# A change to a kernel

A Trainium2 kernel in Tile. Each change is traced through the code before it is run; then its result is given, and at the end why.

## The inputs

From the reference program:

~~~python
D_MODEL = 2048
BATCH = 1
SEQ = 256
DEPTH = 1
GRID_W = 64
CTX_LEN = 256
NA_HEADS = 8
NA_HEAD_DIM = 128
NA_WIDTH = NA_HEADS * NA_HEAD_DIM
NA_KH_MAX = 8
NA_KW = 16
FT_GROUPS = 4
FT_GROUP_DIM = 128
FT_WIDTH = FT_GROUPS * FT_GROUP_DIM
POOL_WINDOWS = (2, 4, 8, 16)
POOL_GROUP_DIM = 128
POOL_WIDTH = len(POOL_WINDOWS) * POOL_GROUP_DIM
SC_WIDTH = 512
SC_CONV = 3
N_BRANCH = 4
IN_WIDTH = 3 * NA_WIDTH + FT_WIDTH + POOL_WIDTH + 3 * SC_WIDTH
D_FF = 256 * math.ceil(8 * D_MODEL / (3 * 256))
N_MOD = 6
RMS_EPS = 1e-6
kernel_name = 'hybrid_natten_fnet_pool_shortconv_dit'
_drawn_inputs = setup_inputs
def setup_inputs(seed: int = 0) -> dict:
    key = jax.random.key(seed)
    ks = jax.random.split(key, 32)
    f32 = jnp.float32
    L = DEPTH
    D = D_MODEL
    def nrm(k, shape, scale):
        return jax.random.normal(k, shape, f32) * scale
    return {
        'x': nrm(ks[0], (BATCH, SEQ, D), 1.0),
        'c': nrm(ks[1], (BATCH, D), 1.0),
        'ctx': nrm(ks[2], (BATCH, CTX_LEN, D), 1.0),
        'c_ctx': nrm(ks[3], (D,), 1.0),
        'w_mod': nrm(ks[4], (L, D, N_MOD * D), D ** -0.5),
        'b_mod': nrm(ks[5], (L, N_MOD * D), 0.01),
        'norm1_w': 1.0 + nrm(ks[6], (L, D), 0.05),
        'w_in': nrm(ks[7], (L, D, IN_WIDTH), D ** -0.5),
        'q_norm_w': 1.0 + nrm(ks[8], (L, NA_HEAD_DIM), 0.05),
        'k_norm_w': 1.0 + nrm(ks[9], (L, NA_HEAD_DIM), 0.05),
        'rpb': nrm(ks[10], (L, NA_HEADS, 2 * NA_KH_MAX - 1, 2 * NA_KW - 1), 0.5),
        'w_pool': nrm(ks[11], (L, len(POOL_WINDOWS), POOL_GROUP_DIM, POOL_GROUP_DIM), POOL_GROUP_DIM ** -0.5),
        'pool_scale': 1.0 + nrm(ks[12], (L, POOL_WIDTH), 0.05),
        'conv_w': nrm(ks[13], (L, SC_CONV, SC_WIDTH), SC_CONV ** -0.5),
        'w_gate': nrm(ks[14], (L, N_BRANCH, D, D), D ** -0.5),
        'w_pa': nrm(ks[15], (L, NA_WIDTH, D), NA_WIDTH ** -0.5),
        'w_pb': nrm(ks[16], (L, FT_WIDTH, D), FT_WIDTH ** -0.5),
        'w_pc': nrm(ks[17], (L, POOL_WIDTH, D), POOL_WIDTH ** -0.5),
        'w_pd': nrm(ks[18], (L, SC_WIDTH, D), SC_WIDTH ** -0.5),
        'w_o': nrm(ks[19], (L, D, D), D ** -0.5),
        'norm2_w': 1.0 + nrm(ks[20], (L, D), 0.05),
        'w_ffn_gate': nrm(ks[21], (L, D, D_FF), D ** -0.5),
        'w_ffn_up': nrm(ks[22], (L, D, D_FF), D ** -0.5),
        'w_ffn_down': nrm(ks[23], (L, D_FF, D), D_FF ** -0.5),
    }
def setup_inputs(seed=0):
    import zlib
    import numpy as np
    out = dict(_drawn_inputs(seed))
    spreads = {}
    factors = {'ctx': 2.671,
     'b_mod': 2.836,
     'q_norm_w': 8.0,
     'k_norm_w': 8.0,
     'rpb': 5.824,
     'pool_scale': 4.224,
     'norm2_w': 2.701}
    for name, (base, spread) in spreads.items():
        noise = np.random.default_rng([zlib.crc32(name.encode()), seed]).standard_normal(out[name].shape)
        drawn = base * np.exp(spread * noise) if base else spread * noise
        out[name] = jnp.asarray(drawn.astype(out[name].dtype))
    for name, factor in factors.items():
        out[name] = (out[name] * factor).astype(out[name].dtype)
    return out
~~~

## The kernel

This version passes the check below.

~~~python
from contextlib import ExitStack, nullcontext
import concourse.bass as bass
import concourse.tile as tile
from concourse import mybir
from concourse.masks import make_identity
from concourse._compat import with_exitstack
F32 = mybir.dt.float32
F32R = mybir.dt.float32r
AF = mybir.ActivationFunctionType
ALU = mybir.AluOpType
AX = mybir.AxisListType
PSUM = bass.MemoryType.PSUM
P = 128
D = 2048
S = 256
NT = S // P
KT = D // P
INW = 5632
FF = 5632
NH = 8
GRID_W = 64
FG_LEAD = 4
LEFT = 6
WIN = 5 * 31 + GRID_W
ROWS = S // GRID_W
EPS = 1e-6
HALF = S + 2
LOAD_AT = 8
NORM2_AHEAD = 300
WO_TAIL = 8
NRAW = 5
NMRAW = 5
LAG = 3
NU = 34
CHUNKS = (1, 1, 2, 4, 4, 4)
R_C, R_CC, R_N1, R_N2, R_QN, R_KN, R_PS, R_CV, R_END = 0, 16, 32, 48, 64, 65, 66, 70, 82
@with_exitstack
def block_kernel(ctx: ExitStack, tc: tile.TileContext, t_in, out):
    nc = tc.nc
    x_d, ctx_d = t_in["x"], t_in["ctx"]
    w_mod, w_in = t_in["w_mod"], t_in["w_in"]
    const = ctx.enter_context(tc.tile_pool(name="const", bufs=1))
    up = ctx.enter_context(tc.tile_pool(name="up", bufs=1))
    wp = ctx.enter_context(tc.tile_pool(name="wp", bufs=1))
    sm = ctx.enter_context(tc.tile_pool(name="sm", bufs=1))
    psa = ctx.enter_context(tc.tile_pool(name="psa", bufs=4, space=PSUM))
    pst = ctx.enter_context(tc.tile_pool(name="pst", bufs=4, space=PSUM))
    def U(name, dtype=F32):
        return up.tile([P, 1024], dtype, tag="u", name=name, bufs=NU)
    def half(name, dtype=F32):
        return sm.tile([P, 512], dtype, tag="half", name=name, bufs=4)
    def acc_ps(name):
        return psa.tile([P, 512], F32, tag="acc", name=name)
    def tr_ps(name):
        return pst.tile([P, 512], F32, tag="tr", name=name)
    def raw_tile(name):
        return wp.tile([P, 1024], F32, tag="raw", name=name, bufs=NRAW)
    def mod_tile(name):
        return wp.tile([P, 1024], F32, tag="mraw", name=name, bufs=NMRAW)
    def split(src, name, shape, roomy=False):
        n = 1
        for s_ in shape:
            n *= s_
        assert n <= 1024
        if roomy:
            hi, lo = U(name + "h", F32R), U(name + "l", F32R)
        else:
            hi = wp.tile([P, 1024], F32R, tag="hi", name=name + "h", bufs=3)
            lo = wp.tile([P, 1024], F32R, tag="lo", name=name + "l", bufs=3)
        if len(shape) == 2:
            hv = hi[:, :n].rearrange("p (a b) -> p a b", a=shape[0])
            lv = lo[:, :n].rearrange("p (a b) -> p a b", a=shape[0])
        else:
            hv, lv = hi[:, :n], lo[:, :n]
        state["act"] = nc.scalar.copy(hv, src)
        state["dve"] = nc.vector.tensor_tensor(lv, src, hv.bitcast(F32), ALU.subtract)
        return hv, lv
    def mm3(ps, xh, xl, wh, wl, first, last):
        nc.tensor.matmul(ps, lhsT=xh, rhs=wh, start=first, stop=False)
        nc.tensor.matmul(ps, lhsT=xh, rhs=wl, start=False, stop=False)
        state["pe"] = nc.tensor.matmul(ps, lhsT=xl, rhs=wh, start=False, stop=last)
        state["pes"].append(state["pe"])
    def gemm(xT, w, row0, nk, col0, name, tail=1, inside=(), lead=1):
        pieces = []
        ps = [acc_ps(f"{name}_ps{t}") for t in range(NT)]
        for k0 in range(0, nk, 2):
            raw = raw_tile(f"{name}_w{k0}")
            rv = raw.rearrange("p (k f) -> p k f", k=2)
            r = row0 + k0 * P
            nc.sync.dma_start(
                rv, w[r:r + 2 * P, col0:col0 + 512].rearrange("(k p) f -> p k f", p=P))
            pump()
            wh, wl = split(rv, f"{name}_{k0}", (2, 512),
                           k0 + 2 * tail >= nk and tail > 1 or 6 <= k0 < 2 * lead)
            pieces += [(k0 + j, wh[:, j, :], wl[:, j, :]) for j in range(2)]
            next_step()
            if k0 == 4:
                for do in inside:
                    do()
            if k0 < 2 * lead - 2:
                continue
            if k0 == 2 * lead - 2 and lead > 1:
                tiles = [(p_, t) for t in range(NT) for p_ in pieces]
                pieces = []
            elif k0 + 2 * tail < nk:
                tiles = [(p_, t) for p_ in pieces for t in range(NT)]
                pieces = []
            elif k0 == nk - 2:
                tiles = [(p_, t) for t in range(NT) for p_ in pieces]
            else:
                continue
            for (kt, h_, l_), t in tiles:
                xh, xl = xT(kt)
                sl = slice(t * P, (t + 1) * P)
                mm3(ps[t], xh[:, sl], xl[:, sl], h_, l_, kt == 0, kt == nk - 1)
        return ps
    def tsplit(hi, lo, src):
        nc.scalar.copy(hi, src)
        nc.vector.tensor_tensor(lo, src, hi.bitcast(F32), ALU.subtract)
    steps = []
    jobs = []
    state = {"tick": 0, "hold": True, "pes": []}
    def behind(*sets):
        stack = ExitStack()
        for key in sets:
            stack.enter_context(tc.issue_after(evicted[key].ins))
        return stack
    def pin(engine):
        return tc.issue_after(state[engine].ins)
    def pump():
        state["tick"] += 3
        if state["tick"] >= 5:
            state["tick"] -= 5
            if jobs and not state["hold"]:
                jobs.pop(0)()
    def next_step():
        if steps:
            steps.pop(0)()
    packA = sm.tile([R_END, P], F32, name="packA")
    nc.sync.dma_start(packA, t_in["packA"])
    xtok = {}
    def load_tokens(which, src):
        for t in range(NT):
            for hf in range(2):
                xtok[which, t, hf] = U(f"{which}_tok{t}{hf}")
                state["load"] = nc.sync.dma_start(xtok[which, t, hf],
                                                  src[t * P:(t + 1) * P, hf * 1024:(hf + 1) * 1024])
    load_tokens("x", x_d)
    packB = sm.tile([96, P], F32, name="packB")
    nc.sync.dma_start(packB, t_in["packB"])
    ident = const.tile([P, P], F32, name="ident")
    make_identity(nc, ident)
    ones = const.tile([P, P], F32R, name="ones")
    nc.vector.tensor_scalar(ones, ident, 0.0, 1.0, ALU.mult, ALU.add)
    mhalf = const.tile([P, 1], F32, name="mhalf")
    nc.gpsimd.memset(mhalf, -0.5)
    colA = const.tile([P, R_END], F32, name="colA")
    colB = const.tile([P, 96], F32, name="colB")
    pt = tr_ps("ps_colA")
    nc.tensor.transpose(pt[:, :R_END], packA, ident[:R_END, :R_END])
    nc.vector.tensor_copy(colA, pt[:, :R_END])
    cs = const.tile([P, 2, KT], F32, name="cs")
    sg = sm.tile([P, 2 * KT], F32, name="sg")
    nc.scalar.activation(sg, colA[:, R_C:R_N1], AF.Sigmoid)
    nc.vector.tensor_tensor(cs.rearrange("p r k -> p (r k)"), sg, colA[:, R_C:R_N1], ALU.mult)
    cst = const.tile([P, KT, 32], F32, name="cst")
    nc.gpsimd.memset(cst, 0.0)
    nc.vector.tensor_copy(cst[:, :, 0:2], cs.rearrange("p r k -> p k r"))
    pt = tr_ps("ps_colB")
    nc.tensor.transpose(pt[:, :96], packB, ident[:96, :96])
    nc.vector.tensor_copy(colB, pt[:, :96])
    qks = const.tile([P, 2], F32, name="qks")
    nc.vector.tensor_scalar(qks[:, 0:1], colA[:, R_QN:R_QN + 1], float(P) ** -0.5, None, ALU.mult)
    nc.vector.tensor_copy(qks[:, 1:2], colA[:, R_KN:R_KN + 1])
    modA = const.tile([P, KT, 2], F32, name="modA")
    modB = const.tile([P, KT, 2], F32, name="modB")
    def mod1(kt0, nk):
        nf = nk * P
        box = {}
        def part(k0):
            if k0 == 0:
                box["ps"] = tr_ps(f"mod1_ps{kt0}")
            ps = box["ps"]
            kn = 4 // nk
            rvs = []
            for ka in range(k0, k0 + 4, kn):
                raw = mod_tile(f"mod1_w{kt0}_{ka}")
                nc.sync.dma_start(raw, t_in["mod1"][kt0 * KT // 4 + ka * nk // 4])
                rvs.append(raw.rearrange("p (k s f) -> p k s f", k=kn, s=2))
            for j in range(4):
                kk = k0 + j
                nc.tensor.matmul(
                    ps[32 * j:32 * j + 32, :2 * nf],
                    lhsT=cst[:, kk, :],
                    rhs=rvs[j // kn][:, j % kn, :, :].rearrange("p s f -> p (s f)"),
                    start=k0 == 0, stop=k0 == KT - 4)
        def finish():
            ps = box["ps"]
            msb = half(f"msb{kt0}")
            nc.vector.tensor_copy(msb[:, :2 * nf], ps[:, :2 * nf])
            pt_ = tr_ps(f"mod1_t{kt0}")
            for i in range(2 * nk):
                nc.tensor.transpose(pt_[:, i * P:(i + 1) * P], msb[:, i * P:(i + 1) * P], ident)
            red = sm.tile([P, 2, nk, 2], F32, tag=f"red{nk}", name=f"red{kt0}", bufs=2)
            nc.vector.tensor_reduce(
                red.rearrange("p s k r -> p (s k) r"),
                pt_[:, :2 * nf].rearrange("p (i j r) -> p i r j", j=4, r=32)[:, :, 0:2, :],
                AX.X, ALU.add)
            for s_ in range(2):
                nc.vector.tensor_tensor(
                    red[:, s_], red[:, s_],
                    colB[:, s_ * KT + kt0:s_ * KT + kt0 + nk].unsqueeze(2).to_broadcast([P, nk, 2]),
                    ALU.add)
            nc.vector.tensor_copy(modB[:, kt0:kt0 + nk, :], red[:, 0])
            nc.vector.scalar_tensor_tensor(
                modA[:, kt0:kt0 + nk, :], red[:, 1], 1.0,
                colA[:, R_N1 + kt0:R_N1 + kt0 + nk].unsqueeze(2).to_broadcast([P, nk, 2]),
                ALU.add, ALU.mult)
        return [lambda k0=k0: part(k0) for k0 in range(0, KT, 4)] + [finish]
    def rstd_of(ss, out_, n, scale):
        nc.vector.tensor_scalar(ss, ss, scale, EPS, ALU.mult, ALU.add)
        nc.gpsimd.tensor_tensor(out_, ss, mhalf.to_broadcast([P, n]), ALU.pow)
    def norm_input(which):
        ssq = sm.tile([P, NT, 2], F32, name=f"ssq_{which}")
        rs = sm.tile([P, NT], F32, name=f"rs_{which}")
        def squares(t):
            for hf in range(2):
                scr = U(f"scr_{which}{t}{hf}")
                nc.scalar.activation(scr, xtok[which, t, hf], AF.Square,
                                     accum_out=ssq[:, t, hf:hf + 1])
        def scale(t):
            ss = sm.tile([P, 1], F32, tag="ss1", name=f"ss_{which}{t}", bufs=2)
            nc.vector.tensor_tensor(ss, ssq[:, t, 0:1], ssq[:, t, 1:2], ALU.add)
            rstd_of(ss, rs[:, t:t + 1], 1, 1.0 / D)
            for hf in range(2):
                nc.vector.tensor_scalar(xtok[which, t, hf], xtok[which, t, hf], rs[:, t:t + 1],
                                        None, ALU.mult)
        return [lambda do=do, t=t: do(t) for t in range(NT) for do in (squares, scale)]
    hxh = [None] * 4
    hxl = [None] * 4
    hc = {}
    def make_h(kt, r, which):
        q, j = divmod(kt, 4)
        if r == 0:
            if hxh[q] is None:
                hxh[q] = U(f"hxh{q}", F32R).rearrange("p (k t) -> p k t", k=4)
                hxl[q] = U(f"hxl{q}", F32R).rearrange("p (k t) -> p k t", k=4)
            hi, lo = hxh[q][:, j, :], hxl[q][:, j, :]
        else:
            hi, lo = hc[kt]
        ps = tr_ps(f"h_tp{which}{kt}")
        c0 = (kt % 8) * P
        for t in range(NT):
            nc.tensor.transpose(ps[:, t * P:(t + 1) * P], xtok[which, t, kt // 8][:, c0:c0 + P], ident)
        a_, b_ = modA[:, kt, r:r + 1], modB[:, kt, r:r + 1]
        nc.scalar.activation(hi, ps[:, :S], AF.Identity, bias=b_, scale=a_)
        hf = sm.tile([P, S], F32, tag="hf", name=f"hf{which}{kt}", bufs=2)
        nc.vector.tensor_scalar(hf, ps[:, :S], a_, b_, ALU.mult, ALU.add)
        nc.vector.tensor_tensor(lo, hf, hi.bitcast(F32), ALU.subtract)
    def hx(kt):
        return hxh[kt // 4][:, kt % 4, :], hxl[kt // 4][:, kt % 4, :]
    xin = [None] * 11
    evicted = {}
    cin = [None] * 6
    def evict(ps, dst, first, g, t):
        if first:
            ins = (nc.vector.tensor_copy if (g + t) % 2 else nc.scalar.copy)(dst, ps)
            evicted.setdefault((g, t), ins)
        else:
            nc.vector.tensor_tensor(dst, dst, ps, ALU.add)
    def in_groups(kt0, nk, c0, cw):
        first = kt0 == 0
        kn, cn = min(nk, 2), 1024 // min(nk, 2)
        done = {}
        for c in range(c0, c0 + cw, cn):
            pw = min(cn, c0 + cw - c)
            for ka in range(0, nk, kn):
                raw = raw_tile(f"in_w{kt0}_{c}_{ka}")
                rv = raw[:, :kn * pw].rearrange("p (k f) -> p k f", k=kn)
                r = (kt0 + ka) * P
                with tc.issue_after(state["load"].ins) if first and c == 2048 else nullcontext():
                    nc.sync.dma_start(
                        rv, w_in[r:r + kn * P, c:c + pw].rearrange("(k p) f -> p k f", p=P))
                with behind(*{1024: ((7, 0), (7, 1)), 2048: ((9, 0), (9, 1))}.get(c, ())
                            if first else ()):
                    wh, wl = split(rv, f"in{kt0}_{c}_{ka}", (kn, pw))
                for gc in range(0, pw, 512):
                    done.setdefault(c + gc, []).append(
                        (ka, ka + kn, wh[:, :, gc:gc + 512], wl[:, :, gc:gc + 512]))
        todo = [(gc // 512, which) for gc in done
                for which in (("x", "c") if 2 <= gc // 512 < 6 else ("x",))]
        if first:
            todo.sort(key=lambda gw: gw[1] == "c")
        for g, which in todo:
            store = xin if which == "x" else cin
            if first:
                store[g] = U(f"in_{which}{g}").rearrange("p (t f) -> p t f", t=NT)
            for t in range(NT):
                next_step()
                ps = acc_ps(f"in_ps{which}{kt0}_{g}_{t}")
                sl = slice(t * P, (t + 1) * P)
                for ka, kb, wh, wl in done[g * 512]:
                    for kk in range(ka, kb):
                        hi, lo = hx(kt0 + kk) if which == "x" else hc[kt0 + kk]
                        mm3(ps, hi[:, sl], lo[:, sl], wh[:, kk - ka, :], wl[:, kk - ka, :],
                            kk == 0, kk == nk - 1)
                evict(ps, store[g][:, t, :], first, g, t)
    starts = [sum(CHUNKS[:i]) for i in range(len(CHUNKS))]
    def prep(i):
        k0, n = starts[i], CHUNKS[i]
        todo = []
        for k in range(k0, k0 + n, 2):
            todo += mod1(k, min(2, n))
        for k in range(k0, k0 + n):
            todo.append(lambda k=k: make_h(k, 0, "x"))
        def ctx_h(k):
            if (k - k0) % 4 == 0:
                ch = U(f"hch{k}", F32R).rearrange("p (k t) -> p k t", k=4)
                cl = U(f"hcl{k}", F32R).rearrange("p (k t) -> p k t", k=4)
                for kk in range(k, min(k + 4, k0 + n)):
                    hc[kk] = (ch[:, kk - k, :], cl[:, kk - k, :])
            make_h(k, 1, "c")
        for k in range(k0, k0 + n):
            todo.append(lambda k=k: ctx_h(k))
        return todo
    macc = {}
    gbc = {}
    col2 = {}
    def mod_start(m):
        macc[m] = [U(f"macc{m}_{h_}") for h_ in range(2)]
        for h_ in range(2):
            nc.gpsimd.memset(macc[m][h_], 0.0)
            c0 = m * D + h_ * 1024
            nc.gpsimd.dma_start(macc[m][h_][0:1, :], t_in["b_mod"][0:1, c0:c0 + 1024])
    mod_raw = {}
    def mod_load(m, kk, h_):
        if (kk, h_) == (0, 0):
            mod_start(m)
        raw = mod_raw[m, kk, h_] = mod_tile(f"mod{m}_{kk}{h_}")
        c0 = m * D + h_ * 1024
        nc.sync.dma_start(raw, w_mod[kk * P:(kk + 1) * P, c0:c0 + 1024])
    def mod_sum(m, kk, h_):
        with tc.issue_after(state["dve"].ins):
            nc.vector.scalar_tensor_tensor(
                macc[m][h_], mod_raw.pop((m, kk, h_)), cs[:, 0, kk:kk + 1], macc[m][h_],
                ALU.mult, ALU.add)
    def mod_bcast(m, h_):
        g = U(f"gbc{m}_{h_}")
        gh, gl = split(macc[m][h_], f"gbc{m}_{h_}", (1024,))
        for n in range(2):
            ps = tr_ps(f"gbc_ps{m}_{h_}{n}")
            sl = slice(n * 512, n * 512 + 512)
            nc.tensor.matmul(ps, lhsT=ones, rhs=gh[:, sl], start=True, stop=False)
            nc.tensor.matmul(ps, lhsT=ones, rhs=gl[:, sl], start=False, stop=True)
            nc.scalar.copy(g[:, sl], ps)
        gbc.setdefault(m, []).append(g)
    def mod_cols(m):
        c_ = const.tile([P, KT], F32, name=f"modcol{m}")
        for n in range(4):
            ps = tr_ps(f"mc_ps{m}_{n}")
            for i in range(4):
                o_ = (n % 2) * 512 + i * P
                nc.tensor.transpose(ps[:, i * P:(i + 1) * P], macc[m][n // 2][:, o_:o_ + P], ident)
            nc.vector.tensor_reduce(c_[:, n * 4:n * 4 + 4], ps.rearrange("p (i j) -> p i j", i=4),
                                    AX.X, ALU.add)
        col2[m] = c_
    def bcasts(m):
        return [lambda: mod_bcast(m, 0), lambda: mod_bcast(m, 1)]
    mod_end = {2: bcasts(2), 3: [lambda: mod_cols(3)], 4: [lambda: mod_cols(4)], 5: bcasts(5)}
    units = [(m, kk, h_) for m in mod_end for kk in range(KT) for h_ in range(2)]
    def mod_job(i):
        if i >= LAG:
            mod_sum(*units[i - LAG])
        if i < len(units):
            mod_load(*units[i])
    for i in range(len(units) + LAG):
        jobs.append(lambda i=i: mod_job(i))
        if i >= LAG and units[i - LAG][1:] == (KT - 1, 1):
            jobs += mod_end[units[i - LAG][0]]
    bT = {}
    def bt_tiles(i, n):
        for _ in range(n):
            q = len(bT.setdefault(i, []))
            bT[i].append((U(f"bTh{i}_{q}", F32R).rearrange("p (k t) -> p k t", k=4),
                          U(f"bTl{i}_{q}", F32R).rearrange("p (k t) -> p k t", k=4)))
    def bx(i):
        return lambda kt: (bT[i][kt // 4][0][:, kt % 4, :], bT[i][kt // 4][1][:, kt % 4, :])
    def qk_norm(get, name):
        box = {}
        def squares():
            scr = box["scr"] = U(f"sq_{name}")
            with pin("act"):
                nc.scalar.activation(scr, get().rearrange("p t f -> p (t f)"), AF.Square)
        def factors():
            ss = sm.tile([P, 8], F32, tag="ssh", name=f"ssh_{name}", bufs=3)
            box["rs"] = rs = sm.tile([P, 8], F32, tag="rsh", name=f"rsh_{name}", bufs=3)
            with pin("dve"):
                nc.vector.tensor_reduce(ss, box["scr"].rearrange("p (h d) -> p h d", d=P), AX.X, ALU.add)
                rstd_of(ss, rs, 8, 1.0 / P)
        def scale():
            v3 = get().rearrange("p t (h d) -> p (t h) d", d=P)
            with pin("dve"):
                nc.vector.tensor_tensor(v3, v3, box["rs"].unsqueeze(2).to_broadcast([P, 8, P]), ALU.mult)
        return squares, factors, scale
    rpb = t_in["rpb"]
    wmask = const.tile([P, GRID_W], F32, name="wmask")
    nc.gpsimd.dma_start(wmask, t_in["wmask"])
    biases = {}
    def window_load(h0):
        w_ = sm.tile([P, 2, WIN], F32, tag="window", name=f"window{h0}", bufs=1)
        for hf in range(2):
            src = bass.AP(rpb.tensor, rpb.offset + h0 * 15 * 31 + (5 - hf) * 31 - 48,
                          [[1, GRID_W], [15 * 31, 2], [1, WIN]])
            nc.gpsimd.dma_start(w_[hf * GRID_W:(hf + 1) * GRID_W], src)
        return w_
    def bias_of(b, w_, i):
        for t in range(NT):
            v = w_[:, i, (1 - t) * 62:(1 - t) * 62 + GRID_W]
            v = bass.AP(v.tensor, v.offset, [v.ap[0], [31, ROWS], [1, GRID_W]])
            nc.gpsimd.tensor_tensor(b[:, i, t, :].rearrange("p (a c) -> p a c", a=ROWS), v,
                                    wmask.unsqueeze(1).to_broadcast([P, ROWS, GRID_W]), ALU.add)
        return b[:, i]
    windows = {}
    def bias_load(h0):
        windows[h0] = window_load(h0)
    def bias_mask(h0):
        b = U(f"bias{h0}").rearrange("p (h t f) -> p h t f", h=2, t=NT)
        for i in range(2):
            biases[h0 + i] = bias_of(b, windows[h0], i)
    def reverse(v):
        return v.rearrange("p (r c) -> p r c", c=GRID_W)[:, :, ::-1]
    def head(h):
        g, o_ = h // 4, (h % 4) * P
        box = {}
        sls = [slice(t * P, (t + 1) * P) for t in range(NT)]
        def operands():
            qf = box["qf"] = U(f"qf{h}")
            pa, pb = tr_ps(f"qk_ps{h}"), tr_ps(f"ck_ps{h}")
            with pin("pe"):
                for t in range(NT):
                    nc.tensor.transpose(pa[:, t * P:(t + 1) * P], xin[g][:, t, o_:o_ + P], ident)
                    nc.tensor.transpose(pa[:, S + t * P:S + (t + 1) * P], xin[2 + g][:, t, o_:o_ + P], ident)
                    nc.tensor.transpose(pb[:, t * P:(t + 1) * P], cin[2 + g][:, t, o_:o_ + P], ident)
            with pin("act"):
                nc.scalar.mul(qf[:, 0:S].rearrange("p (r c) -> p r c", c=GRID_W), reverse(pa[:, 0:S]), qks[:, 0:1])
                nc.scalar.mul(qf[:, 2 * S:3 * S], pb[:, :S], qks[:, 1:2])
            with pin("dve"):
                nc.vector.tensor_scalar(qf[:, S:2 * S], pa[:, S:2 * S], qks[:, 1:2], None, ALU.mult)
        def scores():
            qf = box["qf"]
            box["p"] = p_ = U(f"p{h}").rearrange("p (t f) -> p t f", t=NT)
            box["sum"] = sm.tile([P, NT], F32, tag="sum", name=f"sum{h}", bufs=2)
            s_ps = [tr_ps(f"s_ps{h}{t}") for t in range(NT)]
            with pin("pe"):
                for t in range(NT):
                    nc.tensor.matmul(s_ps[t], lhsT=qf[:, sls[t]], rhs=qf[:, S:3 * S], start=True, stop=True)
            for t in range(NT):
                nmx = sm.tile([P, 1], F32, tag="nmx", name=f"nmx{h}{t}", bufs=2)
                with pin("dve"):
                    nc.vector.tensor_tensor(s_ps[t][:, :S], s_ps[t][:, :S], biases[h][:, t, :], ALU.add)
                    nc.vector.tensor_reduce(nmx, s_ps[t], AX.X, ALU.max, negate=True)
                with pin("act"):
                    nc.scalar.activation(p_[:, t, :], s_ps[t], AF.Exp, bias=nmx, scale=1.0,
                                         accum_out=box["sum"][:, t:t + 1])
        def normalise():
            rc = sm.tile([P, NT], F32, tag="rc", name=f"rc{h}", bufs=2)
            with pin("dve"):
                nc.vector.reciprocal(rc, box["sum"])
                for t in range(NT):
                    nc.vector.tensor_scalar(box["p"][:, t, :], box["p"][:, t, :], rc[:, t:t + 1], None, ALU.mult)
        def turn():
            box["pT"] = U(f"pT{h}").rearrange("p (j q) -> p j q", j=4)
            for t in range(NT):
                p_ps = tr_ps(f"p_ps{h}{t}")
                with pin("pe"):
                    for j in range(4):
                        nc.tensor.transpose(p_ps[:, j * P:(j + 1) * P], box["p"][:, t, j * P:(j + 1) * P], ident)
                with pin("act"):
                    nc.scalar.copy(box["pT"][:, :, sls[t]], p_ps.rearrange("p (j q) -> p j q", j=4))
        def values():
            o_ps = tr_ps(f"o_ps{h}")
            with pin("pe"):
                for j in range(4):
                    v_ = xin[4 + g] if j < 2 else cin[4 + g]
                    nc.tensor.matmul(o_ps[:, :S], lhsT=v_[:, j % 2, o_:o_ + P], rhs=box["pT"][:, j, :],
                                     start=j == 0, stop=j == 3)
            if h % 4 == 0:
                bt_tiles(0, 1)
            hi, lo = bT[0][h // 4]
            tsplit(hi[:, h % 4, :].rearrange("p (r c) -> p r c", c=GRID_W),
                   lo[:, h % 4, :].rearrange("p (r c) -> p r c", c=GRID_W), reverse(o_ps[:, :S]))
        return operands, scores, normalise, turn, values
    tables = {}
    def load_tables():
        dl = mod_tile("dft_l")[:, :2 * HALF].rearrange("p (t f) -> p t f", t=2)
        nc.sync.dma_start(dl, t_in["dft_l"].rearrange("(t p) f -> p t f", p=P))
        small = mod_tile("dft_d")
        dd = small[:, :2 * P].rearrange("p (s f) -> p s f", s=2)
        nc.sync.dma_start(dd, t_in["dft_d"].rearrange("s p f -> p s f"))
        wpool = small[:, 512:].rearrange("p (g f) -> p g f", g=4)
        nc.sync.dma_start(wpool, t_in["w_pool"].rearrange("g p f -> p g f"))
        tables.update(dl=dl, dd=dd, wpool=wpool)
    def skewed(one, two, n):
        def both(i):
            with pin("pe"):
                if i < n:
                    one(i)
                if i > 1:
                    two(i - 2)
        return [lambda i=i: both(i) for i in range(n + 2)]
    def fourier():
        a_ = {}
        def tokens(g):
            ps = tr_ps(f"ft_ps{g}")
            for t in range(NT):
                nc.tensor.matmul(ps[:, :HALF], lhsT=xin[6][:, t, g * P:(g + 1) * P],
                                 rhs=tables["dl"][:, t, :], start=t == 0, stop=t == NT - 1)
            a_[g] = half(f"ft_a{g}")
            h_ = HALF // 2
            nc.scalar.copy(a_[g].rearrange("p (s k) -> p s k", s=2)[:, :, :h_],
                           ps[:, :HALF].rearrange("p (s k) -> p s k", s=2))
            nc.vector.tensor_copy(a_[g][:, h_:S], ps[:, 1:h_ - 1][:, ::-1])
            nc.vector.tensor_scalar(a_[g][:, S + h_:], ps[:, h_ + 1:HALF - 1][:, ::-1], -1.0, None, ALU.mult)
        def features(g):
            if g == 0:
                bt_tiles(1, 1)
            po = tr_ps(f"ft_o{g}")
            for s_ in range(2):
                nc.tensor.matmul(po[:, :S], lhsT=tables["dd"][:, s_, :], rhs=a_[g][:, s_ * S:(s_ + 1) * S],
                                 start=s_ == 0, stop=s_ == 1)
            tsplit(bT[1][0][0][:, g, :], bT[1][0][1][:, g, :], po[:, :S])
            if g == 3:
                load_pool()
        return skewed(tokens, features, 4)
    def load_pool():
        am = tables["pool_m"] = []
        for g in range(4):
            am.append(half(f"pool_m{g}").rearrange("p (t f) -> p t f", t=2))
            nc.sync.dma_start(am[g], t_in["pool_m"][g].rearrange("(t p) f -> p t f", p=P))
    def pooling():
        a_ = {}
        def tokens(g):
            ps = tr_ps(f"pool_ps{g}")
            for t in range(NT):
                nc.tensor.matmul(ps[:, :S], lhsT=xin[7][:, t, g * P:(g + 1) * P],
                                 rhs=tables["pool_m"][g][:, t, :], start=t == 0, stop=t == NT - 1)
            a_[g] = U(f"pool_a{g}")
            nc.scalar.copy(a_[g][:, :S], ps[:, :S])
        def features(g):
            if g == 0:
                bt_tiles(2, 1)
            po = tr_ps(f"pool_o{g}")
            nc.tensor.matmul(po[:, :S], lhsT=tables["wpool"][:, g, :], rhs=a_[g][:, :S], start=True, stop=True)
            y_ = a_[g][:, 512:]
            nc.vector.tensor_scalar(y_[:, :S], po[:, :S], colA[:, R_PS + g:R_PS + g + 1], None, ALU.mult)
            tsplit(bT[2][0][0][:, g, :], bT[2][0][1][:, g, :], y_[:, :S])
        return skewed(tokens, features, 4)
    def conv_gate():
        nc.gpsimd.tensor_tensor(xin[10], xin[10], xin[8], ALU.mult)
    def short_conv():
        box = {}
        def tokens(b):
            if b == 0:
                bt_tiles(3, 1)
            ps = tr_ps(f"cv_ps{b}")
            for t in range(NT):
                nc.tensor.transpose(ps[:, t * P:(t + 1) * P], xin[10][:, t, b * P:(b + 1) * P], ident)
                nc.tensor.transpose(ps[:, S + t * P:S + (t + 1) * P], xin[9][:, t, b * P:(b + 1) * P], ident)
            cv = U(f"cv{b}")
            up_ = cv[:, :S + 2]
            nc.gpsimd.memset(up_[:, 0:1], 0.0)
            nc.gpsimd.memset(up_[:, S + 1:S + 2], 0.0)
            nc.scalar.copy(up_[:, 1:S + 1], ps[:, :S])
            box[b] = cv, ps
        def features(b):
            cv, ps = box[b]
            up_, y_ = cv[:, :S + 2], cv[:, 512:]
            w_ = [colA[:, R_CV + 4 * i + b:R_CV + 4 * i + b + 1] for i in range(3)]
            with pin("dve"):
                nc.vector.tensor_scalar(y_[:, :S], up_[:, 0:S], w_[0], None, ALU.mult)
                nc.vector.scalar_tensor_tensor(y_[:, :S], up_[:, 1:S + 1], w_[1], y_[:, :S], ALU.mult, ALU.add)
                nc.vector.scalar_tensor_tensor(y_[:, :S], up_[:, 2:S + 2], w_[2], y_[:, :S], ALU.mult, ALU.add)
                nc.vector.tensor_tensor(y_[:, :S], y_[:, :S], ps[:, S:], ALU.mult)
            tsplit(bT[3][0][0][:, b, :], bT[3][0][1][:, b, :], y_[:, :S])
        return skewed(tokens, features, 4)
    w_branch = (t_in["w_pa"], t_in["w_pb"], t_in["w_pc"], t_in["w_pd"])
    yT = []
    ytok = {}
    made = set()
    def made_by(i, todo):
        return todo + [lambda: made.add(i)]
    def gate(n, i, first):
        if first:
            ytok[n] = U(f"y{n}").rearrange("p (t f) -> p t f", t=NT)
        y = ytok[n]
        ps = gemm(hx, t_in["w_gate"][i], 0, KT, n * 512, f"gt{i}_{n}")
        sgt = U(f"sg{i}_{n}").rearrange("p (t f) -> p t f", t=NT)
        for t in range(NT):
            nc.scalar.activation(sgt[:, t, :], ps[t], AF.Sigmoid)
        while i not in made:
            next_step()
        br = gemm(bx(i), w_branch[i], 0, 8 if i == 0 else 4, n * 512, f"br{i}_{n}")
        for t in range(NT):
            if first:
                nc.vector.tensor_tensor(y[:, t, :], sgt[:, t, :], br[t], ALU.mult)
            else:
                nc.vector.tensor_tensor(sgt[:, t, :], sgt[:, t, :], br[t], ALU.mult)
                nc.vector.tensor_tensor(y[:, t, :], y[:, t, :], sgt[:, t, :], ALU.add)
    def merge(n):
        y = ytok[n]
        yh = U(f"yh{n}", F32R).rearrange("p (k t) -> p k t", k=4)
        yl = U(f"yl{n}", F32R).rearrange("p (k t) -> p k t", k=4)
        for pr in range(2):
            ps = tr_ps(f"y_tp{n}{pr}")
            for j in range(2):
                for t in range(NT):
                    b = pr * 2 + j
                    nc.tensor.transpose(ps[:, (j * 2 + t) * P:(j * 2 + t + 1) * P],
                                        y[:, t, b * P:(b + 1) * P], ident)
            tsplit(yh[:, 2 * pr:2 * pr + 2, :], yl[:, 2 * pr:2 * pr + 2, :],
                   ps.rearrange("p (k t) -> p k t", k=2))
        yT.append((yh, yl))
    def nop():
        pass
    for step in mod1(0, 1):
        step()
    for step in norm_input("x"):
        step()
    first = prep(0)[5:]
    first.pop(0)()
    in_groups(0, 1, 0, 1024)
    load_tokens("c", ctx_d)
    todo = prep(1)
    in_groups(0, 1, 3072, 1024)
    def tied(do, *sets):
        def step():
            with behind(*sets):
                do()
        return step
    sq0, nm0, sq1, nm1 = norm_input("c")
    tied(sq0, (7, 1))()
    steps += [nop, nop, tied(sq1, (8, 0)), nop, tied(nm0, (9, 0)), nop]
    in_groups(0, 1, 4096, 1536)
    def context():
        with pin("pe"):
            first.pop(0)()
    steps += [todo[0], todo[1], tied(nm1, (10, 1)), todo[2], nop, nop, context] + todo[3:]
    in_groups(0, 1, 1024, 2048)
    while steps:
        next_step()
    for i in range(1, len(CHUNKS) - 1):
        nk = CHUNKS[i]
        cols = 2048 // nk
        tiles = [(c, min(cols, INW - c)) for c in range(0, INW, cols)]
        todo = prep(i + 1)
        per = -(-len(todo) // len(tiles))
        for c, w_ in tiles:
            in_groups(starts[i], nk, c, w_)
            for _ in range(per):
                if todo:
                    todo.pop(0)()
        while todo:
            todo.pop(0)()
    def last(g):
        in_groups(starts[-1], CHUNKS[-1], g * 512, 512)
    last(0)
    last(2)
    Op, Sc, No, Tu, Va = zip(*[head(h) for h in range(NH)])
    Sq, Fa, Mu = zip(*[qk_norm(lambda st=st, g=g: st[g], n_) for n_, st, g in (
        ("q0", xin, 0), ("k0", xin, 2), ("c0", cin, 2), ("q1", xin, 1), ("k1", xin, 3), ("c1", cin, 3))])
    Bi, Ma = [[lambda f=f, h=h: f(h) for h in (0, 2, 4, 6)] for f in (bias_load, bias_mask)]
    steps += [Bi[0], Sq[0], Sq[1], Fa[0], Sq[2], Fa[1], Mu[0], Fa[2], Mu[1], Mu[2]]
    last(4)
    last(1)
    last(3)
    steps += [Ma[0], Op[0], Bi[1], Sc[0], Sq[3], No[0], Op[1], Tu[0], Sc[1], Va[0], No[1], Fa[3], Tu[1], Ma[1]]
    for g in (5, 6, 7, 8, 9, 10):
        last(g)
        if g == LOAD_AT:
            load_tables()
    steps += made_by(1, fourier()) + [Va[1], Op[2], Mu[3], Sc[2]]
    gate(0, 1, True)
    steps += made_by(2, pooling()) + [No[2], Sq[4], Tu[2], conv_gate, Op[3]]
    gate(0, 2, False)
    state["hold"] = False
    steps += made_by(3, short_conv())
    steps += [Sc[3], Va[2], Fa[4], No[3], Sq[5], Tu[3]]
    gate(0, 3, False)
    steps += [Bi[2], Mu[4], Fa[5], Va[3], Mu[5], Ma[2], Op[4], Bi[3], Sc[4], Op[5], No[4], Sc[5], Tu[4],
              No[5], Va[4], Ma[3], Op[6], Tu[5], Sc[6], Va[5], No[6], Op[7], Tu[6], Sc[7], Va[6], No[7], nop,
              Tu[7], nop]
    steps += made_by(0, [Va[7]])
    for i in (1, 2, 3):
        gate(1, i, i == 1)
    for n in range(2):
        gate(n, 0, False)
        merge(n)
    for n in range(2, 4):
        for idx, i in enumerate((1, 2, 3, 0)):
            gate(n, i, idx == 0)
        merge(n)
    xres = []
    for n in range(4):
        xr = U(f"xres{n}").rearrange("p (t f) -> p t f", t=NT)
        nc.gpsimd.dma_start(xr, x_d[:, n * 512:(n + 1) * 512].rearrange("(t p) f -> p t f", p=P))
        xres.append(xr)
    ssq = sm.tile([P, NT, 4], F32, name="ssq2")
    ss2 = sm.tile([P, NT], F32, name="ss2")
    rs2 = sm.tile([P, NT], F32, name="rs2")
    wo_last = []
    def residual(n, t, ps, gsl, tmps):
        tmp = tmps[:, t * 512:(t + 1) * 512]
        nc.vector.tensor_tensor(tmp, ps, gsl, ALU.mult)
        added = nc.vector.tensor_tensor(xres[n][:, t, :], xres[n][:, t, :], tmp, ALU.add)
        nc.scalar.activation(tmp, xres[n][:, t, :], AF.Square, accum_out=ssq[:, t, n:n + 1])
        return added
    wo_later = []
    for n in range(4):
        while n == 2 and 4 not in col2:
            jobs.pop(0)()
        state["hold"] = n > 1
        ps = gemm(lambda kt: (yT[kt // 4][0][:, kt % 4, :], yT[kt // 4][1][:, kt % 4, :]),
                  t_in["w_o"], 0, KT, n * 512, f"wo{n}", tail=WO_TAIL if n == 3 else 1,
                  inside=wo_later)
        wo_later = []
        gsl = gbc[2][n // 2][:, (n % 2) * 512:(n % 2) * 512 + 512]
        tmps = U(f"tmp{n}")
        for t in range(NT):
            if n == 3:
                wo_last.append((ps[t], gsl, tmps))
                continue
            wo_later.append(lambda a=(n, t, ps[t], gsl, tmps): residual(*a))
    a2 = const.tile([P, KT], F32, name="a2")
    nc.vector.scalar_tensor_tensor(a2, col2[4], 1.0, colA[:, R_N2:R_N2 + KT], ALU.add, ALU.mult)
    h2 = [(U(f"h2h{q}", F32R).rearrange("p (k t) -> p k t", k=4),
           U(f"h2l{q}", F32R).rearrange("p (k t) -> p k t", k=4)) for q in range(4)]
    def norm2(t):
        added = residual(3, t, *wo_last[t])
        nc.vector.tensor_reduce(ss2[:, t:t + 1], ssq[:, t, :], AX.X, ALU.add)
        rstd_of(ss2[:, t:t + 1], rs2[:, t:t + 1], 1, 1.0 / D)
        sl = slice(t * P, (t + 1) * P)
        xns = []
        for q in range(4):
            xn = U(f"xn2_{q}{t}")
            xns.append(xn)
            if q % 2 == 0:
                nc.scalar.activation(xn[:, :512], xres[q][:, t, :], AF.Copy, scale=rs2[:, t:t + 1])
            else:
                nc.vector.tensor_scalar(xn[:, :512], xres[q][:, t, :], rs2[:, t:t + 1], None, ALU.mult)
        for q in range(4):
            xn, hf = xns[q][:, :512], xns[q][:, 512:]
            ps = tr_ps(f"h2_tp{q}{t}")
            with tc.issue_after(wo_pe.ins) if t == 0 else nullcontext():
                for b in range(4):
                    nc.tensor.transpose(ps[:, b * P:(b + 1) * P], xn[:, b * P:(b + 1) * P], ident)
            for b in range(4):
                kt = q * 4 + b
                bs = slice(b * P, (b + 1) * P)
                if b % 2 == 0:
                    nc.vector.tensor_scalar(hf[:, bs], ps[:, bs], a2[:, kt:kt + 1],
                                            col2[3][:, kt:kt + 1], ALU.mult, ALU.add)
                else:
                    nc.scalar.activation(hf[:, bs], ps[:, bs], AF.Identity, scale=a2[:, kt:kt + 1],
                                         bias=col2[3][:, kt:kt + 1])
            tsplit(h2[q][0][:, :, sl], h2[q][1][:, :, sl], hf.rearrange("p (k t) -> p k t", k=4))
        return added
    wo_pe = state["pes"][-LEFT - 1]
    with tc.high_priority(offset=NORM2_AHEAD):
        added = norm2(0)
    norm2(1)
    def h2x(kt):
        return h2[kt // 4][0][:, kt % 4, :], h2[kt // 4][1][:, kt % 4, :]
    mT = []
    for n in range(FF // 512):
        with tc.issue_after(added.ins) if n == 0 else nullcontext():
            pg = gemm(h2x, t_in["w_ffn_gate"], 0, KT, n * 512, f"fg{n}", lead=FG_LEAD if n == 0 else 1)
        m = U(f"mid{n}").rearrange("p (t f) -> p t f", t=NT)
        for t in range(NT):
            nc.scalar.activation(m[:, t, :], pg[t], AF.Silu)
        state["hold"] = False
        pu = gemm(h2x, t_in["w_ffn_up"], 0, KT, n * 512, f"fu{n}")
        for t in range(NT):
            nc.vector.tensor_tensor(m[:, t, :], m[:, t, :], pu[t], ALU.mult)
        mh = U(f"mh{n}", F32R).rearrange("p (k t) -> p k t", k=4)
        ml = U(f"ml{n}", F32R).rearrange("p (k t) -> p k t", k=4)
        for pr in range(2):
            ps = tr_ps(f"m_tp{n}{pr}")
            for j in range(2):
                for t in range(NT):
                    b = pr * 2 + j
                    nc.tensor.transpose(ps[:, (j * 2 + t) * P:(j * 2 + t + 1) * P],
                                        m[:, t, b * P:(b + 1) * P], ident)
            tsplit(mh[:, 2 * pr:2 * pr + 2, :], ml[:, 2 * pr:2 * pr + 2, :],
                   ps.rearrange("p (k t) -> p k t", k=2))
        mT.append((mh, ml))
    while jobs:
        jobs.pop(0)()
    for n in range(4):
        ps = gemm(lambda kt: (mT[kt // 4][0][:, kt % 4, :], mT[kt // 4][1][:, kt % 4, :]),
                  t_in["w_ffn_down"], 0, FF // P, n * 512, f"dn{n}")
        gsl = gbc[5][n // 2][:, (n % 2) * 512:(n % 2) * 512 + 512]
        for t in range(NT):
            tmp = half(f"tmpo{n}{t}")
            nc.vector.tensor_tensor(tmp, ps[t], gsl, ALU.mult)
            nc.vector.tensor_tensor(tmp, tmp, xres[n][:, t, :], ALU.add)
            nc.scalar.dma_start(out[t * P:(t + 1) * P, n * 512:(n + 1) * 512], tmp)
def _constants():
    import numpy as np
    m = np.arange(S)
    ang = 2.0 * np.pi * ((m[:, None] * m[None, :]) % S) / S
    dft_l = np.concatenate([np.cos(ang)[:, :HALF // 2], np.sin(ang)[:, :HALF // 2]], axis=1).astype(np.float32)
    m = np.arange(P)
    ang = 2.0 * np.pi * ((m[:, None] * m[None, :]) % P) / P
    norm = 1.0 / np.sqrt(float(S * P))
    dft_d = np.stack([np.cos(ang) * norm, -np.sin(ang) * norm]).astype(np.float32)
    pos = np.arange(S)
    pool = []
    for w in (2, 4, 8, 16):
        lo = np.clip(pos - w // 2, 0, S)
        hi = np.clip(pos - w // 2 + w, 0, S)
        a = (pos[:, None] >= lo[None, :]) & (pos[:, None] < hi[None, :])
        pool.append(a / (hi - lo)[None, :].astype(np.float64) - np.eye(S))
    pool = np.stack(pool).astype(np.float32)
    cols = np.arange(GRID_W)
    start = np.clip(cols - 8, 0, GRID_W - 16)
    inside = (cols[None, :] >= start[:, None]) & (cols[None, :] < start[:, None] + 16)
    wmask = np.where(inside, 0.0, -1e30).astype(np.float32)[::-1]
    wmask = np.concatenate([wmask, wmask], axis=0)
    return {"dft_l": dft_l, "dft_d": dft_d, "pool_m": pool, "wmask": wmask}
def kernel(**inputs):
    import numpy as np
    import concourse.bacc as bacc
    from concourse.bass_utils import run_bass_kernel_spmd
    a = {k: np.asarray(v) for k, v in inputs.items()}
    rows = [a["c"], a["c_ctx"], a["norm1_w"], a["norm2_w"], a["q_norm_w"], a["k_norm_w"],
            a["pool_scale"], a["conv_w"]]
    arrays = {
        "x": a["x"].reshape(S, D), "ctx": a["ctx"].reshape(S, D),
        "w_mod": a["w_mod"].reshape(D, 6 * D), "b_mod": a["b_mod"].reshape(1, 6 * D),
        "w_in": a["w_in"].reshape(D, INW), "rpb": a["rpb"].reshape(NH, 15, 31),
        "w_pool": a["w_pool"].reshape(4, P, P),
        "w_gate": a["w_gate"].reshape(4, D, D),
        "w_pa": a["w_pa"].reshape(1024, D), "w_pb": a["w_pb"].reshape(512, D),
        "w_pc": a["w_pc"].reshape(512, D), "w_pd": a["w_pd"].reshape(512, D),
        "w_o": a["w_o"].reshape(D, D), "w_ffn_gate": a["w_ffn_gate"].reshape(D, FF),
        "w_ffn_up": a["w_ffn_up"].reshape(D, FF), "w_ffn_down": a["w_ffn_down"].reshape(FF, D),
        "packA": np.concatenate([r.reshape(-1, P) for r in rows], axis=0),
        "packB": a["b_mod"].reshape(96, P),
    }
    mod1 = []
    w1 = a["w_mod"].reshape(D, 6 * D)[:, :2 * D].reshape(KT, P, 2, D)
    for k0, nk in zip([sum(CHUNKS[:i]) for i in range(len(CHUNKS))], CHUNKS):
        for k in range(k0, k0 + nk, 2):
            n, f = 4 // min(2, nk), min(2, nk) * P
            w_ = w1[:, :, :, k * P:k * P + f].reshape(KT // n, n, P, 2, f)
            mod1.append(w_.transpose(0, 2, 1, 3, 4).reshape(KT // n, P, 1024))
    arrays["mod1"] = np.concatenate(mod1, axis=0)
    arrays.update(_constants())
    nc = bacc.Bacc("TRN2", target_bir_lowering=False, num_devices=1,
                   dynamic_dma_scratch_size=4096)
    feed, t_in = {}, {}
    for name, v in arrays.items():
        v = np.ascontiguousarray(v)
        feed[f"in_{name}"] = v
        t_in[name] = nc.dram_tensor(f"in_{name}", v.shape, mybir.dt.from_np(v.dtype),
                                    kind="ExternalInput").ap()
    out = nc.dram_tensor("out_0", (S, D), F32, kind="ExternalOutput").ap()
    with tile.TileContext(nc) as tc:
        block_kernel(tc, t_in, out)
    r = run_bass_kernel_spmd(nc, [feed], core_ids=[0])
    return np.asarray(r.results[0]["out_0"]).reshape(1, S, D)
~~~

## The check

Each version is built for the chip and then run in the instruction-level simulator with its race detector on. The run must end, and the outputs must be finite and agree with the reference within bounds. A version can fail by a data race, a semaphore race, a deadlock, NaN or inf, wrong values, a read of memory that it has not written, or a refusal by the build. The simulator fills memory that was never written with NaN and refuses most reads of bytes that still belong to an earlier tile. Tile gives a tile its slot at its first write; tiles of one tag take their slots in the order in which the code first writes them, while other ready work may be reordered; a deadlock over slots is found when the kernel is built.

## Change 1, to the kernel above

~~~diff
--- before.py
+++ after.py
@@ -223,19 +223,20 @@
     def norm_input(which):
         ssq = sm.tile([P, NT, 2], F32, name=f"ssq_{which}")
         rs = sm.tile([P, NT], F32, name=f"rs_{which}")
-        def squares(t):
-            for hf in range(2):
-                scr = U(f"scr_{which}{t}{hf}")
-                nc.scalar.activation(scr, xtok[which, t, hf], AF.Square,
-                                     accum_out=ssq[:, t, hf:hf + 1])
-        def scale(t):
+        def squares(t, hf):
+            scr = U(f"scr_{which}{t}{hf}")
+            nc.scalar.activation(scr, xtok[which, t, hf], AF.Square,
+                                 accum_out=ssq[:, t, hf:hf + 1])
+        def scale(t, hf):
+            if hf == 0:
+                return
             ss = sm.tile([P, 1], F32, tag="ss1", name=f"ss_{which}{t}", bufs=2)
             nc.vector.tensor_tensor(ss, ssq[:, t, 0:1], ssq[:, t, 1:2], ALU.add)
             rstd_of(ss, rs[:, t:t + 1], 1, 1.0 / D)
             for hf in range(2):
                 nc.vector.tensor_scalar(xtok[which, t, hf], xtok[which, t, hf], rs[:, t:t + 1],
                                         None, ALU.mult)
-        return [lambda do=do, t=t: do(t) for t in range(NT) for do in (squares, scale)]
+        return [[lambda do=do, t=t, hf=hf: do(t, hf) for t in range(NT) for hf in range(2)] for do in (squares, scale)]
     hxh = [None] * 4
     hxl = [None] * 4
     hc = {}
@@ -268,7 +269,7 @@
             evicted.setdefault((g, t), ins)
         else:
             nc.vector.tensor_tensor(dst, dst, ps, ALU.add)
-    def in_groups(kt0, nk, c0, cw):
+    def halves(kt0, nk, c0, cw):
         first = kt0 == 0
         kn, cn = min(nk, 2), 1024 // min(nk, 2)
         done = {}
@@ -281,12 +282,14 @@
                 with tc.issue_after(state["load"].ins) if first and c == 2048 else nullcontext():
                     nc.sync.dma_start(
                         rv, w_in[r:r + kn * P, c:c + pw].rearrange("(k p) f -> p k f", p=P))
-                with behind(*{1024: ((7, 0), (7, 1)), 2048: ((9, 0), (9, 1))}.get(c, ())
-                            if first else ()):
-                    wh, wl = split(rv, f"in{kt0}_{c}_{ka}", (kn, pw))
+                wh, wl = split(rv, f"in{kt0}_{c}_{ka}", (kn, pw))
                 for gc in range(0, pw, 512):
                     done.setdefault(c + gc, []).append(
                         (ka, ka + kn, wh[:, :, gc:gc + 512], wl[:, :, gc:gc + 512]))
+        return done
+    def in_groups(kt0, nk, c0=0, cw=0, done=None):
+        first = kt0 == 0
+        done = done or halves(kt0, nk, c0, cw)
         todo = [(gc // 512, which) for gc in done
                 for which in (("x", "c") if 2 <= gc // 512 < 6 else ("x",))]
         if first:
@@ -624,7 +627,7 @@
         pass
     for step in mod1(0, 1):
         step()
-    for step in norm_input("x"):
+    for step in sum(zip(*norm_input("x")), ()):
         step()
     first = prep(0)[5:]
     first.pop(0)()
@@ -637,15 +640,24 @@
             with behind(*sets):
                 do()
         return step
-    sq0, nm0, sq1, nm1 = norm_input("c")
-    tied(sq0, (7, 1))()
-    steps += [nop, nop, tied(sq1, (8, 0)), nop, tied(nm0, (9, 0)), nop]
-    in_groups(0, 1, 4096, 1536)
+    sq, nm = norm_input("c")
+    now = halves(0, 1, 4096, 1536)
+    with behind((7, 0), (7, 1)):
+        later = halves(0, 1, 1024, 1024)
+    with pin("act"):
+        sq[0]()
+    def last_piece():
+        with behind((9, 0), (9, 1)):
+            later.update(halves(0, 1, 2048, 1024))
+    steps += [nop, tied(sq[1], (8, 0)), nop, nop, tied(sq[2], (9, 1)), last_piece]
+    in_groups(0, 1, done=now)
     def context():
         with pin("pe"):
             first.pop(0)()
-    steps += [todo[0], todo[1], tied(nm1, (10, 1)), todo[2], nop, nop, context] + todo[3:]
-    in_groups(0, 1, 1024, 2048)
+    tied(sq[3], (10, 0))()
+    steps += [todo[0], lambda: tied(nm[1], (10, 1))(), todo[1], lambda: tied(nm[3], (2, 1))(), todo[2], nop, context]
+    steps += todo[3:]
+    in_groups(0, 1, done=later)
     while steps:
         next_step()
     for i in range(1, len(CHUNKS) - 1):
~~~

### Trace

1. The diff, hunk by hunk.
 - `norm_input`: `squares` takes `(t, hf)` and does one half. `scale` takes `(t, hf)` and returns at `hf == 0`. The return value becomes two lists of four. It touches tag `u` scratch, `ssq`, `rs` and `ss1`.
 - `in_groups` is split. `halves` does the DMA into `raw` (5 slots) and the split into `hi`/`lo` (3 slots each). Its `behind` is removed, and `in_groups` gains `done=None`.
 - The x norm is driven by `sum(zip(*...), ())`.
 - The ctx norm and the chunk 0 columns 4096.., 1024.. and 2048.. are re-sequenced, using `now`, `later`, `last_piece` and two new step lists.

2. The x norm. `norm_input("x")` gives squares for (0,0),(0,1),(1,0),(1,1) and scale for the same pairs. `zip` yields four pairs and `sum(..., ())` concatenates tuples. The calls are sq(0,0), no-op, sq(0,1), scale of token tile 0, sq(1,0), no-op, sq(1,1), scale of token tile 1. Is a column of `ssq` read before it is written? Scale t reads `ssq[:, t, 0:1]` and `ssq[:, t, 1:2]`, both written by the two squares before it. The lambdas bind `do`, `t` and `hf` as defaults, and the inner loop's rebinding of `hf` follows the test. The arithmetic is the old one.

3. `in_groups` for all other callers. Positional calls such as `in_groups(starts[i], nk, c, w_)` leave `done` None, so `halves` runs with the same arguments. With `first` false, the old `behind` had an empty set. For chunk 0, columns 0 and 3072 were not keys of that dict either. Both calls are unchanged.

4. Names behind the first new ties. After `in_groups(0, 1, 3072, 1024)` groups 6 and 7 are evicted, so `evicted[(7, 0)]` (7 odd, VectorE) and `evicted[(7, 1)]` (8 even, ScalarE) exist. `behind((7, 0), (7, 1))` therefore finds both and orders the ScalarE copy and VectorE subtract of the 1024 piece. `pin("act")` then uses that copy, set in `split`. The sync DMA gets no edge from these sets. No lookup fails.

5. Slots of `hi` and `lo`, in write order: #1 column 0, #2 3072, #3 4096, #4 5120 (width 512), #5 1024, #6 2048. #4 takes #1's slot, free after the matmuls of groups 0 and 1. #5 takes #2's, free after groups 6 and 7, which precede the evictions it is tied to. Does #6 wait on a matmul that waits on #6? #3 is read by groups 8 and 9 only (`gc` 0 and 512). In `in_groups(0, 1, done=now)`, `last_piece` is the sixth step, called at group 10, t=1. The code has already emitted all matmuls of 8 and 9. Group 10, t=1 reads #4, which #6 does not need. So three live pieces (#4, #5, #6) fit three slots, and the chain stays acyclic.

6. Slots of `raw`: six pieces on five slots. #6 reuses #1's slot, whose readers are the ScalarE copy and VectorE subtract of the first split. Its DMA also has `issue_after(state["load"].ins)`, and the last ctx load was traced earlier. This wait ends.

7. First step list by hand. Groups 8, 9 and 10, two t each, give six `next_step` calls, and the list has six entries.
 - (8,0): nop.
 - (8,1): sq[1] tied to (8,0), just evicted on ScalarE.
 - (9,0) and (9,1): nops.
 - (10,0): sq[2] tied to (9,1), evicted; 10 is even, so ScalarE.
 - (10,1): `last_piece`, tied to (9,0) on VectorE and (9,1) on ScalarE; both exist.
 
 `steps` was empty before this, so no entry is left over and `later` holds 1024, 1536, 2048 and 2560 before it is used. `tied(sq[3], (10, 0))()` then finds (10,0), on ScalarE.

8. Can tag `u` order close a cycle with the new ties? Write order is scr c00, in_x8 (eviction 8,0), scr c01, in_x9, scr c10, in_x10, scr c11. Scr c00 waits for copy #5, which needs the 1024 load and groups 6 and 7. Scr c01 waits on (8,0), already earlier. Scr c10 waits on (9,1), earlier than in_x10's first write. Every edge points back to earlier code. The scratch has no reader after its own activation, so its slot frees at once, and no tile count grows.

9. Second step list. Groups 2, 3, 4, 5 for x come first, because the sort puts "c" last: eight calls.
 - (2,0) todo[0]; (2,1) nm[1] tied to (10,1); 11 is odd, so VectorE.
 - (3,0) todo[1]; (3,1) nm[3] tied to (2,1), evicted in the previous group, 3 odd, VectorE.
 - (4,0) todo[2]; (4,1) nop; (5,0) context; (5,1) todo[3].
 
 nm[1] is scale(0,1) and nm[3] is scale(1,1), so both ctx tiles are scaled and neither call is the `hf == 0` no-op. All four squares were traced earlier.

10. Is `hc[0]` present, and built from scaled tokens, when group 2 "c" reads it? `first` holds make_h and ctx_h after dropping five mod1 entries, and the first pop took the x one. `context` pops ctx_h at the seventh call, which sets `hc[0]` and transposes `xtok["c", t, 0]` after both scales. The first "c" group comes at the ninth call. The dependency tracking orders the VectorE scaling before the transposes. The order is right.

11. PSUM and operands. mod1 for kt=1 holds one `tr` slot from todo[0] until `finish`, and context's `tr_ps` takes another of four. `acc` users still go one per (g, t). `hi` and `lo` remain F32R and no operand changes engine; the pow stays on GpSimd over SBUF. Each accumulation group still starts with `kk == 0` and ends with `kk == nk - 1` for nk=1, each in its own bank.

12. Remaining code: `while steps` drains todo[4:] (finish, make_h, ctx_h) before chunk 1. `evicted.setdefault` is not overwritten by the "c" groups, and (2,1) is the x eviction when read. The riskiest new access is the sixth `hi`/`lo` write in `last_piece`, with 5120 and 1024 still live. The line placing that step at (10,1), after groups 8 and 9, closes it. The forecast is a pass; the residual risk is an unseen interaction of scheduler order with the ties.

Verdict before the run: it passes the check (chance of passing: 91 in 100).

### Result

The version passed the check. It also gave the right result on a Trainium2 chip.

## Why change 1 passed

A near version read memory that it had not written, or went out of bounds:

~~~text
RuntimeError: Attempt to read data for sbuf tensor ssq_x_152 (id: 30) accessed memory that's uninitialized
~~~

From that version to this one:

~~~diff
--- before.py
+++ after.py
@@ -229,5 +229,5 @@
                                  accum_out=ssq[:, t, hf:hf + 1])
         def scale(t, hf):
-            if hf == 1:
+            if hf == 0:
                 return
             ss = sm.tile([P, 1], F32, tag="ss1", name=f"ss_{which}{t}", bufs=2)
@@ -656,5 +656,5 @@
             first.pop(0)()
     tied(sq[3], (10, 0))()
-    steps += [todo[0], lambda: tied(nm[0], (10, 1))(), todo[1], lambda: tied(nm[2], (2, 1))(), todo[2], nop, context]
+    steps += [todo[0], lambda: tied(nm[1], (10, 1))(), todo[1], lambda: tied(nm[3], (2, 1))(), todo[2], nop, context]
     steps += todo[3:]
     in_groups(0, 1, done=later)
~~~

The easiest place to break is the x norm, which runs `sum(zip(*norm_input("x")), ())` at once. That interleaving calls squares (0,0), scale (0,0), squares (0,1), scale (0,1), then the same for token tile 1. The body of `scale` adds `ssq[:, t, 0:1]` and `ssq[:, t, 1:2]`, so both halves must already be written. `if hf == 0: return` guarantees it: only the call after the second `squares` does work.

The near version returned at `hf == 1`, so scale (0,0) read `ssq[:, 0, 1:2]` before squares (0,1) had written it. Its message names `ssq_x` as uninitialized. Column 1 of token tile 0 is the likely place, since the message gives no index. Tile adds waits for dependencies in traced order; it does not move a later write ahead of an earlier read. The deciding rule is the check's refusal of never-written bytes, shown by the message, together with the call order in the code.

The ctx norm also holds: `tied(sq[3], (10, 0))()` is traced before any ctx scale. The early sixth `hi`/`lo` pair reuses the slot of the 4096 piece, whose readers, groups 8 and 9, are already traced when `last_piece` runs at group 10, t=1.

The trace in hindsight. The forecast was right. Step 2 decided it: it listed the zipped calls and found both `ssq` columns written before scale reads them. One step is false. Step 12 says "`while steps` drains todo[4:]". Here `todo` has seven entries, so todo[4:] has three, and the first three of the eight `next_step` calls in the "c" groups take them; the loop finds nothing. The order before chunk 1 is unchanged. The pass settles the doubt over ties and slot order: the build found no deadlock.

To carry over. When a producer and a consumer are divided into halves and zipped together, run the zipped order by hand and check that the one consumer call that does work comes after every half it reads.
